# A change to a kernel

A Trainium2 kernel in Tile. Each change is traced through the code before it is run; then its result is given, and at the end why.

## The inputs

From the reference program:

~~~python
D_MODEL = 2048
BATCH = 1
SEQ = 256
DEPTH = 2
N_MIXERS = 2
N_RET_LAYERS = (DEPTH + 1) // 2
N_POOL_LAYERS = DEPTH // 2
EPS = 1e-6
N_RET_HEADS = 8
RET_QK_DIM = D_MODEL
RET_V_DIM = 2 * D_MODEL
RET_HEAD_QK = RET_QK_DIM // N_RET_HEADS
RET_HEAD_V = RET_V_DIM // N_RET_HEADS
RET_GATE_DIM = RET_V_DIM
RET_IN_COLS = 2 * RET_QK_DIM + RET_V_DIM + RET_GATE_DIM
RET_CHUNK = 128
ROPE_BASE = 10000.0
POOL_WIDTH = 2 * D_MODEL
POOL_WINDOWS = (2, 4, 8, 16)
POOL_GROUPS = len(POOL_WINDOWS)
POOL_GROUP_DIM = POOL_WIDTH // POOL_GROUPS
kernel_name = "hybrid_retention_pooling_gated"
_drawn_inputs = setup_inputs
def setup_inputs(seed: int = 0) -> dict:
    key = jax.random.key(seed)
    ks = jax.random.split(key, 13)
    f32 = jnp.float32
    nr, npl = N_RET_LAYERS, N_POOL_LAYERS
    return {
        "x": jax.random.normal(ks[0], (BATCH, SEQ, D_MODEL), f32),
        "ret_norm": 1.0 + 0.05 * jax.random.normal(ks[1], (nr, D_MODEL), f32),
        "ret_w_in": jax.random.normal(ks[2], (nr, D_MODEL, RET_IN_COLS), f32) * D_MODEL ** -0.5,
        "ret_gn": 1.0 + 0.05 * jax.random.normal(ks[3], (nr, RET_V_DIM), f32),
        "ret_w_out": jax.random.normal(ks[4], (nr, RET_V_DIM, D_MODEL), f32) * RET_V_DIM ** -0.5,
        "pool_norm": 1.0 + 0.05 * jax.random.normal(ks[5], (npl, D_MODEL), f32),
        "pool_w_in": jax.random.normal(ks[6], (npl, D_MODEL, 2 * POOL_WIDTH), f32) * D_MODEL ** -0.5,
        "pool_w_grp": jax.random.normal(ks[7], (npl, POOL_GROUPS, POOL_GROUP_DIM, POOL_GROUP_DIM), f32) * POOL_GROUP_DIM ** -0.5,
        "pool_b_grp": 0.01 * jax.random.normal(ks[8], (npl, POOL_GROUPS, POOL_GROUP_DIM), f32),
        "pool_scale": 1.0 + 0.1 * jax.random.normal(ks[9], (npl, POOL_WIDTH), f32),
        "pool_w_out": jax.random.normal(ks[10], (npl, POOL_WIDTH, D_MODEL), f32) * POOL_WIDTH ** -0.5,
        "final_norm": 1.0 + 0.05 * jax.random.normal(ks[11], (D_MODEL,), f32),
    }
def setup_inputs(seed=0):
    import zlib
    import numpy as np
    out = dict(_drawn_inputs(seed))
    spreads = {}
    factors = {'pool_b_grp': 8.0}
    for name, (base, spread) in spreads.items():
        noise = np.random.default_rng([zlib.crc32(name.encode()), seed]).standard_normal(out[name].shape)
        drawn = base * np.exp(spread * noise) if base else spread * noise
        out[name] = __import__('jax').numpy.asarray(drawn.astype(out[name].dtype))
    for name, factor in factors.items():
        out[name] = (out[name] * factor).astype(out[name].dtype)
    return out
~~~

## The kernel

This version passes the check below.

~~~python
from contextlib import ExitStack
import concourse.bass as bass
import concourse.tile as tile
from concourse import mybir
from concourse._compat import with_exitstack
F32 = mybir.dt.float32
F32R = mybir.dt.float32r
I32 = mybir.dt.int32
AF = mybir.ActivationFunctionType
ALU = mybir.AluOpType
P = 128
D = 2048
S = 256
KT = D // P
NH = 8
DV = 512
VT = 2 * D // P
WINDOWS = (2, 4, 8, 16)
NG = len(WINDOWS)
GT = VT // NG
PAD = 8
EPS = 1e-6
UNIT = 2048
HALF = UNIT // 2
ORDER = "CCCCSCSCSCSCSCSC"
NS = ORDER.count("S")
CLASSIC = ((0, 0), (0, 1), (1, 0), (2, 0), (3, 0), (1, 1), (2, 1), (4, 0), (3, 1), (4, 1))
FIRST = (16, 12)
SUMS = ("p1", "p5", "p6", "p7", "c11", "c21", "c12", "c22")
HEAD_ORDER = ("vvvvzzzz",) + ("vvvSzSzz",) * (NH - 1)
HEAD_BANKS = {"c11": 0, "c21": 1, "c12": 2, "c22": 3, "p6": 4, "p1": 5, "p5": 6, "p7": 7}
def strassen_blocks(first, j):
    k = first + 4 * (j // 2) + j % 2
    return k, k + 2
def classic_blocks(first):
    return [k4 for k4 in range(VT // 4) if not first <= 4 * k4 < first + 2 * NS]
@with_exitstack
def kernel_body(
    ctx: ExitStack,
    tc: tile.TileContext,
    xT: bass.AP,
    xN: bass.AP,
    ret_in: bass.AP,
    ret_out: bass.AP,
    pool_in: bass.AP,
    pool_grp: bass.AP,
    pool_out: bass.AP,
    vecs: bass.AP,
    g_last: bass.AP,
    rope: bass.AP,
    masks: bass.AP,
    icnt: bass.AP,
    ident: bass.AP,
    out: bass.AP,
):
    nc = tc.nc
    const = ctx.enter_context(tc.tile_pool(name="const", bufs=1))
    wpool = ctx.enter_context(tc.tile_pool(name="wpool", bufs=3))
    act = ctx.enter_context(tc.tile_pool(name="act", bufs=1))
    ev = ctx.enter_context(tc.tile_pool(name="ev", bufs=2))
    psum = ctx.enter_context(tc.tile_pool(name="psum", bufs=1, space=bass.MemoryType.PSUM))
    turns = 0
    def bank(i, name):
        return psum.tile([P, 512], F32, tag=f"b{i}", name=name)
    def next_bank(name):
        nonlocal turns
        turns += 1
        return bank((turns - 1) % 3, name)
    def split(hi, lo, src):
        nc.scalar.copy(hi, src)
        nc.vector.tensor_tensor(out=lo, in0=src, in1=hi.bitcast(F32), op=ALU.subtract)
    def split_scaled(hi, lo, src, scale):
        nc.scalar.activation(hi, src, AF.Identity, scale=scale)
        nc.vector.scalar_tensor_tensor(
            out=lo, in0=src, scalar=scale, in1=hi.bitcast(F32), op0=ALU.mult, op1=ALU.subtract
        )
    def load(src):
        raw = wpool.tile([P, UNIT], F32, tag="raw", name="raw", bufs=3)
        nc.sync.dma_start(out=raw, in_=src)
        return raw
    def pair_of(src, n):
        w = wpool.tile([P, 2, HALF], F32R, tag="w", name="w", bufs=5)
        hi, lo = w[:, 0, :n], w[:, 1, :n]
        split(hi, lo, src)
        return hi, lo
    def weights(src):
        raw = load(src)
        return [pair_of(raw[:, i * HALF : (i + 1) * HALF], HALF) for i in range(2)]
    def stationary(acc, blocks, moving):
        n = len(blocks)
        for k, (hi, lo) in enumerate(blocks):
            nc.tensor.matmul(acc, hi, moving[:, k], start=(k == 0), stop=False)
            nc.tensor.matmul(acc[:, :S], lo, moving[:, k, 0], start=False, stop=(k == n - 1))
    def blocks_of(halves, n=8):
        return [(hi[:, j * P : (j + 1) * P], lo[:, j * P : (j + 1) * P]) for hi, lo in halves for j in range(n)]
    def joined(dst, acc):
        t = ev.tile([P, S], F32, tag="hl", name="hl", bufs=2)
        nc.scalar.copy(t, acc[:, S:])
        nc.vector.tensor_tensor(out=dst, in0=acc[:, :S], in1=t, op=ALU.add)
    def column_sums(sums):
        sp = ev.tile([P, 2, S], F32R, tag="sp", name="sp", bufs=1)
        split(sp[:, 0], sp[:, 1], sums)
        tot = bank(3, "tot")
        nc.tensor.matmul(tot[:, :S], ones, sp[:, 0], start=True, stop=False)
        nc.tensor.matmul(tot[:, :S], ones, sp[:, 1], start=False, stop=True)
        return tot[:, :S]
    def rsqrt(dst, a):
        n = a.shape[-1]
        t = ev.tile([P, n], F32, tag=f"rs_t{n}", name="rs_t", bufs=1)
        nc.vector.tensor_scalar(
            out=t.bitcast(I32), in0=a.bitcast(I32), scalar1=1, scalar2=None, op0=ALU.logical_shift_right
        )
        nc.vector.tensor_scalar(
            out=dst.bitcast(I32), in0=t.bitcast(I32), scalar1=-1.0, scalar2=float(0x5F3759DF),
            op0=ALU.mult, op1=ALU.add,
        )
        newton(dst, a, 3)
    def newton(dst, a, steps):
        n = a.shape[-1]
        t = ev.tile([P, n], F32, tag=f"rs_t{n}", name="rs_t", bufs=1)
        if n == 1:
            nc.vector.tensor_scalar(out=a, in0=a, scalar1=-0.5, scalar2=None, op0=ALU.mult)
        for _ in range(steps):
            if n == 1:
                nc.vector.tensor_scalar(out=t, in0=dst, scalar1=dst, scalar2=a, op0=ALU.mult, op1=ALU.mult)
                nc.vector.tensor_scalar(out=dst, in0=t, scalar1=1.5, scalar2=dst, op0=ALU.add, op1=ALU.mult)
                continue
            nc.vector.tensor_tensor(out=t, in0=dst, in1=dst, op=ALU.mult)
            nc.vector.scalar_tensor_tensor(out=t, in0=t, scalar=-0.5, in1=a, op0=ALU.mult, op1=ALU.mult)
            nc.vector.scalar_tensor_tensor(out=dst, in0=t, scalar=1.5, in1=dst, op0=ALU.add, op1=ALU.mult)
    def rms(dst, src, scale):
        a = ev.tile([P, S], F32, tag="rs_a", name="rs_a", bufs=1)
        nc.vector.tensor_scalar(out=a, in0=src, scalar1=scale, scalar2=EPS, op0=ALU.mult, op1=ALU.add)
        rsqrt(dst, a)
    def wide(ap, n):
        return ap[:, None, :].broadcast_to([P, n, S])
    class Sum:
        def __init__(self, i, name, n):
            self.tile, self.n, self.done = bank(i, name), n, 0
        def add(self, a_hi, a_lo, w_hi, w_lo):
            for a, w in ((a_hi, w_hi), (a_hi, w_lo), (a_lo, w_hi)):
                nc.tensor.matmul(self.tile, a, w, start=(self.done == 0), stop=(self.done == self.n - 1))
                self.done += 1
    def forms_at(blocks):
        return blocks.rearrange("p k a s -> p (k a s)").rearrange("p (i f l t) -> p i f l t", f=4, l=2, t=P)
    def sides(A, first, i, a, s, forms):
        blocks = A[:, first + 4 * i : first + 4 * i + 4]
        nc.vector.tensor_tensor(out=a, in0=blocks[:, :, 0].bitcast(F32), in1=blocks[:, :, 1].bitcast(F32), op=ALU.add)
        a11, a21, a12, a22 = a[:, :2, :P], a[:, :2, P:], a[:, 2:, :P], a[:, 2:, P:]
        def put(form, src):
            split(forms[:, :, form, 0], forms[:, :, form, 1], src)
        nc.vector.tensor_tensor(out=s, in0=a21, in1=a22, op=ALU.subtract)
        put(0, s)
        nc.vector.tensor_tensor(out=a21, in0=a11, in1=a21, op=ALU.subtract)
        put(2, a21)
        nc.vector.tensor_tensor(out=s, in0=s, in1=a11, op=ALU.subtract)
        put(1, s)
        nc.vector.tensor_tensor(out=s, in0=s, in1=a12, op=ALU.add)
        put(3, s)
    def strassen_unit(raw, s, blocks, forms, sums):
        b = raw.rearrange("p (m f) -> p m f", m=4)
        nc.vector.tensor_tensor(out=s[0], in0=b[:, 1:3], in1=b[:, None, 0].broadcast_to([P, 2, 512]), op=ALU.add)
        b_hi, b_lo = pair_of(raw[:, 512:1536], 1024)
        nc.vector.tensor_tensor(out=s[1][:, 0], in0=s[0][:, 0], in1=b[:, 2], op=ALU.add)
        nc.vector.tensor_tensor(out=s[1][:, 1], in0=s[1][:, 0], in1=b[:, 3], op=ALU.add)
        b21 = pair_of(raw[:, 1536:], 512)
        t_pairs = [pair_of(x.rearrange("p m f -> p (m f)"), 1024) for x in s]
        def cut(pair, i):
            return pair[0][:, i * 512 : (i + 1) * 512], pair[1][:, i * 512 : (i + 1) * 512]
        s1, s2, s3, s4 = ((forms[:, m, 0], forms[:, m, 1]) for m in range(4))
        a11, a12, a22 = blocks
        sums["p1"].add(*a11, *cut((b_hi, b_lo), 0))
        sums["c12"].add(*s4, *cut((b_hi, b_lo), 1))
        sums["c11"].add(*a12, *b21)
        sums["p5"].add(*s1, *cut(t_pairs[0], 0))
        sums["p7"].add(*s3, *cut(t_pairs[0], 1))
        sums["p6"].add(*s2, *cut(t_pairs[1], 0))
        sums["c21"].add(*a22, *cut(t_pairs[1], 1))
    vec = const.tile([P, 128], F32, name="vec")
    nc.sync.dma_start(out=vec, in_=vecs)
    g_ret, g_pool = vec[:, 0:16], vec[:, 16:32]
    gn, b_grp, scl = vec[:, 32:64], vec[:, 64:96], vec[:, 96:128]
    ones_f = const.tile([P, P], F32, name="ones_f")
    nc.gpsimd.memset(ones_f, 1.0)
    ones = const.tile([P, P], F32R, name="ones")
    nc.scalar.copy(ones, ones_f)
    hs = act.tile([P, KT, 2, S], F32R, tag="hs", name="hs")
    with tc.tile_pool(name="rt", bufs=1) as rt:
        cold = bank(0, "cold")
        for _ in range(13):
            nc.tensor.matmul(cold[:, :P], ones_f, ones_f, start=True, stop=True)
        xin = act.tile([P, KT * S + 4 * UNIT], F32, tag="os", name="xin")
        raw4 = xin[:, KT * S :].rearrange("p (u f) -> p u f", u=4)
        xin = xin[:, : KT * S].rearrange("p (k s) -> p k s", s=S)
        qk = rt.tile([P, 4, S], F32, tag="qk", name="qk")
        accs = [bank(4 + c, "acc") for c in range(4)]
        for u in range(4):
            raw = raw4[:, u]
            queue = nc.scalar if u == 0 else nc.sync
            queue.dma_start(out=xin[:, 4 * u : 4 * u + 4], in_=xT[:, 4 * u : 4 * u + 4])
            for i in range(2 if u == 0 else 1):
                ws = slice(i * HALF, (i + 1) * HALF) if u == 0 else slice(0, UNIT)
                nc.sync.dma_start(out=raw[:, ws], in_=ret_in[u][:, ws])
            for i in range(2):
                w = wpool.tile([P, 2, HALF], F32R, tag="w", name="w", bufs=5)
                hi, lo = w[:, 0], w[:, 1]
                for j in range(2):
                    k = 4 * u + 2 * i + j
                    split_scaled(hs[:, k, 0], hs[:, k, 1], xin[:, k], g_ret[:, k : k + 1])
                    if u == 0 and i == 0:
                        ws = slice(j * 512, (j + 1) * 512)
                        split(hi[:, ws], lo[:, ws], raw[:, ws])
                if u or i:
                    split(hi, lo, raw[:, i * HALF : (i + 1) * HALF])
                for j in range(2):
                    k = 4 * u + 2 * i + j
                    for c in range(4):
                        b = slice((4 * j + c) * P, (4 * j + c + 1) * P)
                        nc.tensor.matmul(accs[c], hi[:, b], hs[:, k], start=(k == 0), stop=False)
                        nc.tensor.matmul(accs[c][:, :S], lo[:, b], hs[:, k, 0], start=False, stop=(k == KT - 1))
        late = rt.tile([P, 1], F32, name="late")
        tc.keep_in_program_order(nc.gpsimd.tensor_copy(out=late, in_=hs[:, 11, 1, :1].bitcast(F32)))
        idt = const.tile([P, P], F32, name="idt")
        tc.keep_in_program_order(nc.gpsimd.dma_start(out=idt, in_=ident))
        rp = rt.tile([P, 2, S], F32, name="rp")
        tc.keep_in_program_order(nc.gpsimd.dma_start(out=rp, in_=rope))
        for c in range(4):
            joined(qk[:, c], accs[c])
        for i in range(4):
            part = xin[:, 4 * i : 4 * i + 4]
            nc.scalar.activation(part, part, AF.Square)
        for n in (8, 4, 2):
            nc.vector.tensor_tensor(out=xin[:, :n], in0=xin[:, :n], in1=xin[:, n : 2 * n], op=ALU.add)
        ssq = ev.tile([P, S], F32, tag="ssq", name="ssq", bufs=1)
        nc.vector.tensor_tensor(out=ssq, in0=xin[:, 0], in1=xin[:, 1], op=ALU.add)
        rs = rt.tile([P, S], F32, name="rs")
        rms(rs, column_sums(ssq), 1.0 / D)
        rpr = rt.tile([P, 2, S], F32, name="rpr")
        nc.vector.tensor_tensor(out=rpr, in0=rp, in1=wide(rs, 2), op=ALU.mult)
        rst = bank(2, "rst")
        rsn = rt.tile([P, 2], F32, name="rsn")
        for t in range(2):
            nc.tensor.transpose(rst[:, t * P : (t + 1) * P], rs[:, t * P : (t + 1) * P], idt)
            nc.vector.tensor_copy(rsn[:, t : t + 1], rst[:, t * P : t * P + 1])
        os = act.tile([P, VT, 2, S], F32R, tag="os", name="os")
        unit = 4
        forms = forms_at(os[:, VT - 4 :])
        def tokens(k, t):
            ts = slice(t * P, (t + 1) * P)
            return hs[:, k, 0, ts], hs[:, k, 1, ts]
        for h in range(NH):
            if h:
                qk = rt.tile([P, 4, S], F32, tag="qk", name="qk")
            for c in range(4 if h else 0):
                blocks = blocks_of(weights(ret_in[unit]))
                unit += 1
                acc = bank(4 + c, "acc")
                stationary(acc, blocks, hs)
                joined(qk[:, c], acc)
            qs = rt.tile([P, 4, 2, S], F32R, tag="qs", name="qs")
            tcos = rt.tile([P, 2, 2, S], F32, tag="tcos", name="tcos")
            tsin = rt.tile([P, 2, 2, S], F32, tag="tsin", name="tsin")
            nc.vector.tensor_tensor(out=tcos.rearrange("p a b s -> p (a b) s"), in0=qk, in1=wide(rpr[:, 0], 4), op=ALU.mult)
            nc.vector.tensor_tensor(out=tsin.rearrange("p a b s -> p (a b) s"), in0=qk, in1=wide(rpr[:, 1], 4), op=ALU.mult)
            qr = qk.rearrange("p (a b) s -> p a b s", a=2)
            nc.vector.tensor_tensor(out=qr[:, :, 0], in0=tcos[:, :, 0], in1=tsin[:, :, 1], op=ALU.subtract)
            nc.vector.tensor_tensor(out=qr[:, :, 1], in0=tsin[:, :, 0], in1=tcos[:, :, 1], op=ALU.add)
            split(qs[:, :, 0], qs[:, :, 1], qk)
            mk = rt.tile([P, S + P], F32, tag="mk", name="mk", bufs=2)
            tc.keep_in_program_order(nc.gpsimd.dma_start(out=mk, in_=masks[h]))
            sc = bank(4, "sc").rearrange("p (m s) -> p m s", s=S)
            n = 0
            for a in range(2):
                for p, q in ((0, 0), (0, 1), (1, 0)):
                    nc.tensor.matmul(sc[:, 0], qs[:, 2 + a, p, :P], qs[:, a, q], start=(n == 0), stop=(n == 5))
                    n += 1
            n = 0
            for a in range(2):
                for p in range(2):
                    nc.tensor.matmul(sc[:, 1], qs[:, 2 + a, p, P:], qs[:, a, :, P:], start=(n == 0), stop=(n == 3))
                    n += 1
            sm = rt.tile([P, S + P], F32, tag="sm", name="sm")
            nc.scalar.copy(sm[:, S:], sc[:, 1, P:])
            nc.vector.tensor_tensor(out=sm[:, S:], in0=sc[:, 1, :P], in1=sm[:, S:], op=ALU.add)
            nc.vector.tensor_tensor(out=sm[:, :S], in0=sc[:, 0], in1=mk[:, :S], op=ALU.mult)
            nc.vector.tensor_tensor(out=sm[:, S:], in0=sm[:, S:], in1=mk[:, S:], op=ALU.mult)
            ss = rt.tile([P, 2, S + P], F32R, tag="ss", name="ss")
            split(ss[:, 0], ss[:, 1], sm)
            order = HEAD_ORDER[h]
            strassen, plain = order.count("S"), {"v": 2 * order.count("S"), "z": 2 * order.count("S")}
            sums = {}
            for name, i in HEAD_BANKS.items():
                n = 3 * strassen * (name != "c22") + 12 * order.count("v") * (name[0] == "c")
                if n:
                    sums[name] = Sum(i, name, n)
            vt = rt.tile([P, 2, DV], F32, tag="vt", name="vt")
            gz = rt.tile([P, 2, DV], F32, tag="gz", name="gz")
            done = 0
            for kind in order:
                unit += 1
                if kind == "S":
                    s = [rt.tile([P, 2, 512], F32, tag=tag, name=tag[:2]) for tag in ("tcos", "tsin")]
                    k1, k2 = strassen_blocks(0, done)
                    strassen_unit(
                        load(ret_in[unit - 1]), s, (tokens(k1, 0), tokens(k2, 0), tokens(k2, 1)), forms[:, done], sums
                    )
                    done += 1
                    if done == strassen:
                        nc.scalar.copy(vt[:, 0], sums["p1"].tile)
                        nc.vector.tensor_tensor(out=vt[:, 1], in0=sums["p6"].tile, in1=vt[:, 0], op=ALU.add)
                        nc.vector.tensor_tensor(out=gz[:, 0], in0=sums["p5"].tile, in1=vt[:, 1], op=ALU.subtract)
                        nc.vector.tensor_tensor(out=vt[:, 1], in0=sums["p7"].tile, in1=vt[:, 1], op=ALU.add)
                        nc.vector.tensor_tensor(out=gz[:, 1], in0=sums["p5"].tile, in1=vt[:, 1], op=ALU.subtract)
                    continue
                halves = weights(ret_in[unit - 1])
                for i, (hi, lo) in enumerate(halves):
                    for j in range(2):
                        for t in range(2):
                            ws = slice(j * 512, (j + 1) * 512)
                            sums[f"c{t + 1}{1 + 'vz'.index(kind)}"].add(*tokens(plain[kind], t), hi[:, ws], lo[:, ws])
                        plain[kind] += 1
            vs = rt.tile([P, 2, 2, DV], F32R, tag="vs", name="vs")
            for t in range(2):
                v, src = vt[:, t], sums[f"c{t + 1}1"].tile
                if strassen:
                    nc.vector.tensor_tensor(out=v, in0=src, in1=v, op=ALU.add)
                    src = v
                vm = rt.tile([P, 1], F32, tag="vm", name="vm", bufs=2)
                nc.scalar.activation(v, src, AF.Identity, scale=rsn[:, t : t + 1], accum_out=vm)
                nc.vector.tensor_scalar(out=vm, in0=vm, scalar1=-1.0 / DV, scalar2=None, op0=ALU.mult)
                nc.scalar.activation(vs[:, t, 0], v, AF.Identity, bias=vm)
                nc.vector.scalar_tensor_tensor(
                    out=vs[:, t, 1], in0=v, scalar=vm, in1=vs[:, t, 0].bitcast(F32), op0=ALU.add, op1=ALU.subtract
                )
            po = [bank(t, "po") for t in range(2)]
            parts = [[(0, slice(0, P))], [(0, slice(P, S)), (1, slice(S, S + P))]]
            var = rt.tile([P, 2], F32, tag="var", name="var")
            ors = rt.tile([P, 2], F32, tag="ors", name="ors")
            for t in range(2):
                n = 3 * len(parts[t])
                for keys, queries in parts[t]:
                    for p, q in ((0, 0), (0, 1), (1, 0)):
                        first, last = n == 3 * len(parts[t]), n == 1
                        nc.tensor.matmul(po[t], ss[:, p, queries], vs[:, keys, q], start=first, stop=last)
                        n -= 1
                sq = rt.tile([P, DV], F32, tag="tsin", name="osq")
                nc.scalar.activation(sq, po[t], AF.Square, accum_out=var[:, t : t + 1])
            nc.vector.tensor_scalar(out=var, in0=var, scalar1=1.0 / DV, scalar2=EPS, op0=ALU.mult, op1=ALU.add)
            rsqrt(ors, var)
            if h == 0:
                a = rt.tile([P, 4, S], F32, tag="tcos", name="a")
                x = rt.tile([P, 2, P], F32, tag="tsin", name="x")
                sides(hs, 0, 0, a, x, forms)
            og = rt.tile([P, 2, DV], F32, tag="tcos", name="og")
            for t in range(2):
                g, src = gz[:, t], sums[f"c{t + 1}2"].tile
                if strassen:
                    nc.vector.tensor_tensor(out=g, in0=src, in1=g, op=ALU.add)
                    src = g
                nc.scalar.activation(g, src, AF.Silu, scale=rsn[:, t : t + 1])
                nc.vector.scalar_tensor_tensor(
                    out=og[:, t], in0=po[t], scalar=ors[:, t : t + 1], in1=g, op0=ALU.mult, op1=ALU.mult
                )
            for i in range(2):
                turned = bank(2 + i, "turned")
                for j in range(2):
                    for t in range(2):
                        nc.tensor.transpose(
                            turned[:, j * S + t * P : j * S + (t + 1) * P], og[:, t, (2 * i + j) * P : (2 * i + j + 1) * P], idt
                        )
                for j in range(2):
                    e = 4 * h + 2 * i + j
                    split_scaled(os[:, e, 0], os[:, e, 1], turned[:, j * S : (j + 1) * S], gn[:, e : e + 1])
    def way_out(A, src, first, forms, tmp, work, y, after, ends=False):
        def blk(k, t):
            ts = slice(t * P, (t + 1) * P)
            return A[:, k, 0, ts], A[:, k, 1, ts]
        for p in range(2):
            plain = len(CLASSIC) // 2 * 12
            sums = {}
            for i, name in enumerate(SUMS):
                n = 0 if name == "c22" else 3 * NS
                sums[name] = Sum(i, name, n + (plain if name[0] == "c" else 0))
            out_of = {(t, c): sums[f"c{t + 1}{c + 1}"] for t in range(2) for c in range(2)}
            classic, strassen, held = iter(CLASSIC), 0, []
            fours = classic_blocks(first)
            def add(t, c, op, in1):
                o = y(t, 2 * p + c)
                nc.vector.tensor_tensor(out=o, in0=o, in1=in1, op=op)
            def rows(unit, t):
                (k4, c), halves = unit
                for i, (hi, lo) in enumerate(halves):
                    for j in range(2):
                        ws = slice(j * 512, (j + 1) * 512)
                        out_of[t, c].add(*blk(4 * fours[k4] + 2 * i + j, t), hi[:, ws], lo[:, ws])
            for n, kind in enumerate(ORDER):
                unit = src[p * len(ORDER) + n]
                if kind == "C":
                    u = (next(classic), weights(unit))
                    if ends and p == 1 and n >= len(ORDER) - 2:
                        held.append(u)
                    else:
                        rows(u, 0)
                        rows(u, 1)
                    if p == 0 and n in (1, 3, 5):
                        a = tmp[:, : 4 * S].rearrange("p (k s) -> p k s", s=S)
                        sides(A, first, n // 2, a, tmp[:, 4 * S : 4 * S + 2 * P].rearrange("p (k s) -> p k s", s=P), forms[n // 2])
                    if not ends and n == 5:
                        for c in (2 * p, 2 * p + 1):
                            tc.keep_in_program_order(nc.gpsimd.dma_start(out=y(None, c), in_=xN[:, :, c * 512 : (c + 1) * 512]))
                    continue
                raw = load(unit)
                s = [work.tile([P, 2, 512], F32, tag=f"s{i}", name=f"s{i}") for i in range(2)]
                k1, k2 = strassen_blocks(first, strassen)
                strassen_unit(raw, s, (blk(k1, 0), blk(k2, 0), blk(k2, 1)), forms[strassen // 2][:, strassen % 2], sums)
                strassen += 1
                if strassen == NS:
                    u = tmp[:, 4 * S + 2 * P :]
                    nc.scalar.copy(u, sums["p1"].tile)
                    add(0, 0, ALU.add, sums["c11"].tile)
                    add(0, 0, ALU.add, u)
                    after(0, 2 * p)
                    nc.vector.tensor_tensor(out=u, in0=u, in1=sums["p6"].tile, op=ALU.add)
                    add(0, 1, ALU.subtract, u)
                    add(1, 0, ALU.add, sums["c21"].tile)
                    nc.vector.tensor_tensor(out=u, in0=u, in1=sums["p7"].tile, op=ALU.add)
                    add(1, 0, ALU.add, u)
                    after(1, 2 * p)
                    add(0, 1, ALU.add, sums["p5"].tile)
                    add(1, 1, ALU.add, sums["p5"].tile)
                    add(1, 1, ALU.subtract, u)
            if held:
                with tc.manual_schedule(engines={mybir.EngineType.PE}):
                    for t in range(2):
                        for u in held:
                            rows(u, t)
            for t in range(2):
                add(t, 1, ALU.add, out_of[t, 1].tile)
                after(t, 2 * p + 1)
    with tc.tile_pool(name="pl", bufs=1) as pl:
        xn = pl.tile([P, 2, D], F32, name="xn")
        part2 = pl.tile([P, 2, 4], F32, name="part2")
        def stream(t, c):
            cs = slice(c * 512, (c + 1) * 512)
            return xn[:, :, cs] if t is None else xn[:, t, cs]
        with tc.tile_pool(name="work1", bufs=1) as work:
            tmp = pl.tile([P, 4 * S + 2 * P + 512], F32, tag="gz", name="tmp")
            forms = pl.tile([P, 4, 4, 2, P], F32R, tag="ms", name="forms")
            hs2 = act.tile([P, KT, 2, S], F32R, tag="hs", name="hs2")
            forms = [forms[:, :2], forms[:, 2:], forms_at(hs2[:, 8:12])]
            def turn(t, c):
                y = stream(t, c)
                sq = ev.tile([P, 512], F32, tag="sq", name="sqy", bufs=1)
                nc.scalar.activation(sq, y, AF.Square, accum_out=part2[:, t, c : c + 1])
                if t == 0:
                    return
                for i in range(2):
                    turned = bank(((0, 1), (2, 3))[c % 2][i], "turned")
                    for j in range(2):
                        n = 4 * c + 2 * i + j
                        for t in range(2):
                            nc.tensor.transpose(
                                turned[:, j * S + t * P : j * S + (t + 1) * P], xn[:, t, n * P : (n + 1) * P], idt
                            )
                    for j in range(2):
                        n = 4 * c + 2 * i + j
                        split_scaled(hs2[:, n, 0], hs2[:, n, 1], turned[:, j * S : (j + 1) * S], g_pool[:, n : n + 1])
            way_out(os, ret_out, FIRST[0], forms, tmp, work, stream, turn)
        second = ctx.enter_context(ExitStack())
        px = second.enter_context(tc.tile_pool(name="px", bufs=1))
        rs = pl.tile([P, S], F32, name="rs2")
        def spread_norm():
            a2 = pl.tile([P, 2], F32, name="a2")
            nc.vector.tensor_reduce(out=a2, in_=part2, op=ALU.add, axis=mybir.AxisListType.X)
            nc.vector.tensor_scalar(out=a2, in0=a2, scalar1=1.0 / D, scalar2=EPS, op0=ALU.mult, op1=ALU.add)
            r2 = pl.tile([P, 2], F32, name="r2")
            rsqrt(r2, a2)
            spread = ev.tile([P, S], F32, tag="ssq", name="spread", bufs=1)
            for t in range(2):
                nc.vector.tensor_scalar(
                    out=spread[:, t * P : (t + 1) * P], in0=idt, scalar1=r2[:, t : t + 1], scalar2=None, op0=ALU.mult
                )
            nc.scalar.copy(rs, column_sums(spread))
        gs = act.tile([P, VT, 2, S], F32R, tag="os", name="gs")
        ubuf = []
        for i in range(3):
            u = px.tile([P, PAD + S], F32, name=f"u{i}")
            nc.vector.memset(u[:, :PAD], 0.0)
            ubuf.append(u)
        wbuf = []
        for i in range(2):
            w = px.tile([P, PAD + S], F32, name=f"w{i}")
            nc.vector.memset(w[:, :PAD], 0.0)
            wbuf.append(w)
        for g, win in enumerate(WINDOWS):
            ms = pl.tile([P, GT, 2, S], F32R, tag="ms", name="ms")
            ic = px.tile([P, S], F32, tag="ic", name="ic")
            tc.keep_in_program_order(nc.gpsimd.dma_start(out=ic, in_=icnt[:, g]))
            for c in range(GT):
                blocks = blocks_of(weights(pool_in[2 * GT * g + c]))
                acc = next_bank("acc")
                stationary(acc, blocks, hs2)
                if g == c == 0:
                    spread_norm()
                u = ubuf[c % 3]
                joined(u[:, PAD:], acc)
                nc.vector.tensor_tensor(out=u[:, PAD:], in0=u[:, PAD:], in1=rs, op=ALU.mult)
                src, step, b = u, 1, 0
                while step < win:
                    dst = wbuf[b]
                    nc.vector.tensor_tensor(
                        out=dst[:, PAD:], in0=src[:, PAD:], in1=src[:, PAD - step : PAD - step + S], op=ALU.add
                    )
                    src, step, b = dst, 2 * step, 1 - b
                mx = px.tile([P, S], F32, tag="mx", name="mx")
                nc.vector.tensor_tensor(out=mx, in0=src[:, PAD:], in1=ic, op=ALU.mult)
                nc.vector.tensor_tensor(out=mx, in0=mx, in1=u[:, PAD:], op=ALU.subtract)
                split(ms[:, c, 0], ms[:, c, 1], mx)
            gz = pl.tile([P, GT, S], F32, tag="gz", name="gz2")
            for c in range(GT):
                blocks = blocks_of(weights(pool_in[2 * GT * g + GT + c]))
                acc = next_bank("acc")
                stationary(acc, blocks, hs2)
                joined(gz[:, c], acc)
                nc.vector.tensor_tensor(out=gz[:, c], in0=gz[:, c], in1=rs, op=ALU.mult)
                nc.scalar.activation(gz[:, c], gz[:, c], AF.Silu)
            for c in range(GT // 2):
                halves = weights(pool_grp[GT // 2 * g + c])
                for i in range(2):
                    e = GT * g + 2 * c + i
                    acc = next_bank("acc")
                    stationary(acc, blocks_of(halves[i : i + 1]), ms)
                    t = ev.tile([P, S], F32, tag="hl", name="hl", bufs=2)
                    nc.scalar.copy(t, acc[:, S:])
                    m = px.tile([P, S], F32, tag="mx", name="m")
                    nc.vector.scalar_tensor_tensor(
                        out=m, in0=acc[:, :S], scalar=b_grp[:, e : e + 1], in1=t, op0=ALU.add, op1=ALU.add
                    )
                    nc.vector.scalar_tensor_tensor(
                        out=m, in0=m, scalar=scl[:, e : e + 1], in1=gz[:, 2 * c + i], op0=ALU.mult, op1=ALU.mult
                    )
                    split(gs[:, e, 0], gs[:, e, 1], m)
        second.close()
        gb = pl.tile([P, D], F32, tag="gz", name="gb")
        tc.keep_in_program_order(nc.gpsimd.dma_start(out=gb, in_=g_last))
        part = pl.tile([P, 2, 4], F32, name="part")
        nc.scalar.activation(part[:, 0, :1], gs[:, VT - 1, 0, :1].bitcast(F32), AF.Square)
        nc.scalar.activation(part[:, 0, :1], part[:, 0, :1], AF.Sqrt)
        base = pl.tile([P, 2], F32, name="base")
        def norm(t, c):
            y, cs = stream(t, c), slice(c * 512, (c + 1) * 512)
            sq = ev.tile([P, 512], F32, tag="sq", name="sqn", bufs=1)
            nc.scalar.activation(sq, y, AF.Square, accum_out=part[:, t, c : c + 1])
            if c == 2:
                nc.vector.tensor_reduce(out=base[:, t : t + 1], in_=part[:, t, :3], op=ALU.add, axis=mybir.AxisListType.X)
                nc.vector.tensor_scalar(
                    out=base[:, t : t + 1], in0=base[:, t : t + 1], scalar1=1.0 / D, scalar2=EPS,
                    op0=ALU.mult, op1=ALU.add,
                )
            nc.gpsimd.tensor_tensor(out=y, in0=y, in1=gb[:, cs], op=ALU.mult)
            if c < 3:
                return
            a = ev.tile([P, 1], F32, tag="rs_a1", name="rs_a", bufs=2)
            r = ev.tile([P, 1], F32, tag="rs_r1", name="rs_r", bufs=2)
            root = ev.tile([P, 1], F32, tag="rs_q1", name="root", bufs=2)
            nc.scalar.activation(root, part[:, t, c : c + 1], AF.Sqrt, scale=1.0 / D, bias=base[:, t : t + 1])
            nc.vector.tensor_scalar(
                out=a, in0=part[:, t, c : c + 1], scalar1=1.0 / D, scalar2=base[:, t : t + 1],
                op0=ALU.mult, op1=ALU.add,
            )
            nc.vector.reciprocal(out=r, in_=root)
            newton(r, a, 1)
            for q in range(4):
                ps = slice(q * 512, (q + 1) * 512)
                piece = xn[:, t, ps]
                if q == 1 or (q > 1 and t == 0):
                    nc.scalar.activation(piece, piece, AF.Identity, scale=r)
                else:
                    eng = nc.gpsimd if t == 0 else nc.vector
                    eng.tensor_scalar(out=piece, in0=piece, scalar1=r, scalar2=None, op0=ALU.mult)
                nc.sync.dma_start(out=out[t][:, ps], in_=piece)
        with tc.tile_pool(name="work2", bufs=1) as work:
            tmp = pl.tile([P, 4 * S + 2 * P + 512], F32, tag="ms", name="tmp")
            forms = act.tile([P, 6, 4, 2, P], F32R, tag="hs", name="forms")
            forms = [forms[:, 2 * i : 2 * i + 2] for i in range(3)]
            way_out(gs, pool_out, FIRST[1], forms, tmp, work, stream, norm, True)
def _layout(inputs):
    import numpy as np
    f = np.float32
    def units(w):
        k, n = w.shape
        w = w.reshape(k // P, P, n // P, P).transpose(2, 1, 0, 3).reshape(n // P, P, k)
        if k == 2 * UNIT:
            w = w.reshape(n // P, P, 2, UNIT).transpose(0, 2, 1, 3)
        elif 2 * k == UNIT:
            w = w.reshape(n // P // 2, 2, P, k).transpose(0, 2, 1, 3)
        return np.ascontiguousarray(w).reshape(-1, P, UNIT)
    def head_units(v, z, order):
        units, j = [], 0
        plain = {"v": 2 * order.count("S"), "z": 2 * order.count("S")}
        for kind in order:
            if kind == "S":
                k1, k2 = strassen_blocks(0, j)
                units.append(np.stack([z[k1], v[k1], z[k2], v[k2]]))
                j += 1
            else:
                units.append((v if kind == "v" else z)[plain[kind] : plain[kind] + 4])
                plain[kind] += 4
        return np.stack(units).transpose(0, 2, 1, 3).reshape(-1, P, UNIT)
    def mixed_units(w, first):
        w = w.reshape(VT, P, 4, 512)
        units = []
        for c in (0, 2):
            classic, j = iter(CLASSIC), 0
            for kind in ORDER:
                if kind == "C":
                    k, i = next(classic)
                    k4 = 4 * classic_blocks(first)[k]
                    units.append(w[k4 : k4 + 4, :, c + i])
                else:
                    k1, k2 = strassen_blocks(first, j)
                    units.append(np.stack([w[k1, :, c + 1], w[k1, :, c], w[k2, :, c + 1], w[k2, :, c]]))
                    j += 1
        return np.stack(units).transpose(0, 2, 1, 3).reshape(-1, P, UNIT)
    def by_partition(v):
        return v.reshape(-1, P).T
    w = inputs["ret_w_in"][0]
    q = units(w[:, :D]).reshape(NH, 2, P, UNIT)
    k = units(w[:, D : 2 * D]).reshape(NH, 2, P, UNIT)
    v = w[:, 2 * D : 4 * D].reshape(KT, P, NH, DV)
    z = w[:, 4 * D :].reshape(KT, P, NH, DV)
    vz = np.stack([head_units(v[:, :, h], z[:, :, h], HEAD_ORDER[h]) for h in range(NH)])
    ret_in = np.concatenate([q, k, vz], axis=1).reshape(-1, P, UNIT)
    first = ret_in[:4].reshape(4, P, 4, 4, P).transpose(2, 1, 3, 0, 4).reshape(4, P, UNIT)
    ret_in = np.concatenate([first, ret_in[4:]])
    w = inputs["pool_w_in"][0]
    u = units(w[:, : 2 * D]).reshape(NG, GT, P, UNIT)
    z = units(w[:, 2 * D :]).reshape(NG, GT, P, UNIT)
    pool_in = np.concatenate([u, z], axis=1).reshape(-1, P, UNIT)
    pool_grp = np.concatenate([units(m) for m in inputs["pool_w_grp"][0]])
    vecs = np.concatenate(
        [
            by_partition(inputs["ret_norm"][0]),
            by_partition(inputs["pool_norm"][0]),
            by_partition(inputs["ret_gn"][0]),
            by_partition(inputs["pool_b_grp"][0]),
            by_partition(inputs["pool_scale"][0]),
        ],
        axis=1,
    )
    half = np.arange(P, dtype=f)
    inv = f(10000.0) ** (-half / f(P))
    ang = np.arange(S, dtype=f)[None, :] * inv[:, None]
    rope = np.stack([np.cos(ang), np.sin(ang)], axis=1)
    lg = np.log1p(-np.exp2(f(-5.0) - np.arange(NH, dtype=f)))
    diff = (np.arange(S)[None, None, :] - np.arange(S).reshape(2, P, 1)).astype(f)
    m = np.where(diff[None] >= 0, np.exp(np.maximum(diff, f(0.0))[None] * lg[:, None, None, None]), f(0.0))
    masks = (m * f(1.0 / 16.0)).transpose(0, 2, 1, 3).reshape(NH, P, 2 * S)
    masks = np.concatenate([masks[:, :, :S], masks[:, :, S + P :]], axis=2)
    t = np.arange(S)
    icnt = np.stack([f(1.0) / np.minimum(t + 1, w).astype(f) for w in WINDOWS])
    icnt = np.broadcast_to(icnt[None], (P, NG, S))
    return {
        "xT": inputs["x"][0].T.reshape(KT, P, S).transpose(1, 0, 2),
        "xN": inputs["x"][0].reshape(2, P, D).transpose(1, 0, 2),
        "ret_in": ret_in,
        "ret_out": mixed_units(inputs["ret_w_out"][0], FIRST[0]),
        "pool_in": pool_in,
        "pool_grp": pool_grp,
        "pool_out": mixed_units(inputs["pool_w_out"][0], FIRST[1]),
        "vecs": vecs,
        "g_last": np.broadcast_to(inputs["final_norm"], (P, D)),
        "rope": rope,
        "masks": masks,
        "icnt": icnt,
        "ident": np.eye(P, dtype=f),
    }
def kernel(**inputs):
    import numpy as np
    import concourse.bacc as bacc
    from concourse.bass_utils import run_bass_kernel_spmd
    nc = bacc.Bacc("TRN2", target_bir_lowering=False, num_devices=1, dynamic_dma_scratch_size=2048)
    arrays, args = {}, []
    for name, a in _layout({n: np.asarray(a) for n, a in inputs.items()}).items():
        a = np.ascontiguousarray(a)
        arrays[f"in_{name}"] = a
        args.append(nc.dram_tensor(f"in_{name}", a.shape, mybir.dt.from_np(a.dtype), kind="ExternalInput").ap())
    args.append(nc.dram_tensor("out", (2, P, D), F32, kind="ExternalOutput").ap())
    with tile.TileContext(nc, schedule_with_timeline_sim=True) as tc:
        kernel_body(tc, *args)
    r = run_bass_kernel_spmd(nc, [arrays], core_ids=[0])
    return r.results[0]["out"].reshape(1, S, D)
~~~

## The check

Each version is built for the chip and then run in the instruction-level simulator with its race detector on. The run must end, and the outputs must be finite and agree with the reference within bounds. A version can fail by a data race, a semaphore race, a deadlock, NaN or inf, wrong values, a read of memory that it has not written, or a refusal by the build. The simulator fills memory that was never written with NaN and refuses most reads of bytes that still belong to an earlier tile. Tile gives a tile its slot at its first write; tiles of one tag take their slots in the order in which the code first writes them, while other ready work may be reordered; a deadlock over slots is found when the kernel is built.

## Change 1, to the kernel above

~~~diff
--- before.py
+++ after.py
@@ -22,7 +22,7 @@
 EPS = 1e-6
 UNIT = 2048
 HALF = UNIT // 2
-ORDER = "CCCCSCSCSCSCSCSC"
+ORDER = "CCCSCSCSCSCSCSCC"
 NS = ORDER.count("S")
 CLASSIC = ((0, 0), (0, 1), (1, 0), (2, 0), (3, 0), (1, 1), (2, 1), (4, 0), (3, 1), (4, 1))
 FIRST = (16, 12)
@@ -402,7 +402,7 @@
                     else:
                         rows(u, 0)
                         rows(u, 1)
-                    if p == 0 and n in (1, 3, 5):
+                    if p == 0 and n in (0, 2, 4):
                         a = tmp[:, : 4 * S].rearrange("p (k s) -> p k s", s=S)
                         sides(A, first, n // 2, a, tmp[:, 4 * S : 4 * S + 2 * P].rearrange("p (k s) -> p k s", s=P), forms[n // 2])
                     if not ends and n == 5:
~~~

### Trace

1. Hunks.
 - Hunk 1: `ORDER` becomes `"CCCSCSCSCSCSCSCC"`. It drives `NS`, `classic_blocks`, the loop in `way_out`, the DRAM layout in `mixed_units`, the eight `SUMS` banks and the `w`, `raw` and `s0`/`s1` tags.
 - Hunk 2: `sides` runs at `n in (0, 2, 4)` instead of `(1, 3, 5)`. It touches `tmp` and `forms[0..2]`.

2. Counts. The new S positions are 3, 5, 7, 9, 11, 13 and the C positions are 0, 1, 2, 4, 6, 8, 10, 12, 14, 15. That gives 6 S and 10 C, so `NS` stays 6 and `CLASSIC` is used exactly once per `p`. `mixed_units` walks the same `ORDER` with the same iterators, so host units and kernel units agree.

3. Are the forms ready in time? `sides` at n=0, 2, 4 has `n // 2` = 0, 1, 2, and all three positions are C, so the branch is reached. Strassen units 0 and 1 (n=3, 5) read `forms[0]`, units 2 and 3 (n=7, 9) read `forms[1]`, and units 4 and 5 (n=11, 13) read `forms[2]`. Each form is written in program order before its first read: 0<3, 2<7, 4<11. This closes.

4. Are the accumulations complete when `strassen == NS` at n=13? `add(0, 0, ALU.add, sums["c11"].tile)` and `sums["c21"]` need every classic unit with c=0, which are `CLASSIC` indices 0, 2, 3, 4, 7. C positions before 13 are 0, 1, 2, 4, 6, 8, 10, 12, eight units, indices 0 to 7. All five c=0 units are in. Indices 8 and 9, `(3, 1)` and `(4, 1)`, go to c12 and c22, which are read only at the end by `add(t, 1, ...)`. `Sum.n` for c11 is 18 + 60 = 78, met at n=13. This closes.

5. Does the longer hold starve a tag? With `ends and p == 1 and n >= len(ORDER) - 2`, n=14 and n=15 are both C now, so two units are held, four `w` tiles out of `bufs=5`. No later `pair_of` follows them in that call, and earlier `w` tiles are released by matmuls already written. `rows(u, t)` then issues t=0 for both units and t=1 for both; the `Sum.done` counters still end on the last matmul of c12 and c22. No slot cycle appears.

6. Which other literal depends on the positions of C? `if not ends and n == 5:` was left unchanged. It stands inside `if kind == "C":`, ahead of the `continue`. In the old string index 5 is C. In the new one index 5 is S. At n=5 the loop skips the C block, runs `raw = load(unit)` and the Strassen unit, and never reaches the `dma_start`. It is skipped for p=0 and for p=1.

7. Who else writes `xn`? The skipped line is `nc.gpsimd.dma_start(out=y(None, c), in_=xN[...])`, with `y` = `stream`, so it loads all of `xn`, columns 0:1024 for p=0 and 1024:2048 for p=1. A search for another writer finds `add`, whose form is `tensor_tensor(out=o, in0=o, in1=in1, op=op)`, and in the second call `norm`. There is no memset and no other DMA from `xN`. So the first access to `xn` is `add(0, 0, ALU.add, sums["c11"].tile)` at n=13, p=0, which reads `xn[:, 0, 0:512]` before any write.

8. What do those bytes hold? `xn` is `[P, 2, D]` F32, 16 KiB per partition, the first tile named in pool `pl`, which opens after `rt` has closed. `rt` had `qk` 4 KiB, `qs` 8 KiB, `tcos` and `tsin` 4 KiB each, `ss` and others, well over 16 KiB in all. If `pl` takes over the region that `rt` gave back, the bytes belong to earlier retention tiles; the simulator refuses such a read. Exact placement is not printed; bytes never written would instead hold NaN. In both cases the residual x is absent.

9. Could the late write order rescue it? Tile gives `xn` its slot at the first write, which is this very `add`, and its read operand has no producer to wait on. No schedule supplies the missing load.

10. Weighing. The forms, the accumulation groups and the held weights all close. One fault is certain on every schedule: the `xN` load vanishes because n=5 is now an S position, and the first `add` reads `xn` unwritten. The forecast is a refused read of memory that was not written for this tile.

Verdict before the run: it reads memory that it has not written, or goes out of bounds (chance of passing: 2 in 100).

### Result

The version read memory that it had not written, or went out of bounds.

~~~text
RuntimeError: Attempt to read data for sbuf tensor xn_4670 (id: 549) accessed memory that's potentially conflicting with
  - qk_4103 (line 253, id: 482)
~~~

## Trying a fix

Steps 6 and 7 found this fault: the read of `xn_4670` (id 549) is their unloaded `xn`, and `qk_4103` (id 482, line 253) is the earlier owner step 8 expected. The guard needs a C position before n=13; 4 keeps the load directly after the third `sides`.

~~~diff
--- before.py
+++ after.py
@@ -406,5 +406,5 @@
                         a = tmp[:, : 4 * S].rearrange("p (k s) -> p k s", s=S)
                         sides(A, first, n // 2, a, tmp[:, 4 * S : 4 * S + 2 * P].rearrange("p (k s) -> p k s", s=P), forms[n // 2])
-                    if not ends and n == 5:
+                    if not ends and n == 4:
                         for c in (2 * p, 2 * p + 1):
                             tc.keep_in_program_order(nc.gpsimd.dma_start(out=y(None, c), in_=xN[:, :, c * 512 : (c + 1) * 512]))
~~~

Position 4 is C, so both passes of the first call load their two column blocks of `xn` before the additions at n=13. The second call still skips the load and keeps its residual. The main remaining risk is the new ending: two held units need four of the five `w` slots inside the manual schedule. Their matmul counts close at 78 for c12 and 60 for c22, so a pass is likely. Chance of passing: 89 in 100.

The patched version passed the check.

The run confirms that the load at a C position cures the fault, with the new `ORDER` kept whole; the patched version was not run on a chip. The patch adds no ordering beyond what the original load had and gives up nothing of the change. C positions 0, 1, 2, 6, 8, 10 and 12 also precede the first addition into `xn`, but were not tried. The two held units passed only together with the other hunks.

## Why change 1 failed

The rule that decides is the check's own: the simulator refuses most reads of bytes that still belong to an earlier tile, and the first `add` into `xn` makes such a read. `xn` is in `pl`, opened after `rt` closed, so its space can be space that an `rt` tile had. Before the change, index 5 of `"CCCCSCSCSCSCSCSC"` was C, so the first call emitted the load. A chip would be harmed too (not run): the code would add the products to leftover bytes instead of x.

The trace in hindsight. The forecast was right. Step 6 decided it by asking which literal still depended on the positions of C, and step 7 by showing that `xn` has no other loader. Step 8 left the placement as a conditional, "If `pl` takes over the region that `rt` gave back"; the message settles it in favour of an earlier tile's bytes. Steps 3 to 5 closed the forms, sums and slots; the patched version keeps those lines and passes.

To carry over. When a string that drives a loop by position is edited, list every literal index compared with the loop counter, check which branch encloses each, and confirm that the work it guards, here a load, is still emitted before its result is first read.
